# A change to a kernel

A Trainium2 kernel in raw Bass. Each change is traced through the code before it is run; then its result is given, and at the end why.

## The inputs

From the reference program:

~~~python
D_MODEL = 1024
BATCH = 1
SEQ = 1024
DEPTH = 1
DEC_BATCH = 8
DEC_SEQ = 8
PAST_LEN = 1024
PAGE_SIZE = 128
D_ATTN = D_MODEL // 2
D_SSM = D_MODEL - D_ATTN
H_A = 4
DV = D_ATTN // H_A
DQK = DV // 2
Q_BLOCK = 128
SSM_CH = 16
SSM_GROUPS = D_SSM // SSM_CH
SSM_P = 64
PEER_HEADS = 8
PEER_KEYS = 128
PEER_EXPERTS = PEER_KEYS * PEER_KEYS
PEER_TOPK = 16
PEER_DKEY = 256
PEER_DHALF = PEER_DKEY // 2
PEER_BLOCK = 128
ALPHA = (2.0 * DEPTH) ** 0.25
BETA = (8.0 * DEPTH) ** -0.25
EPS = 1e-5
MASK_VALUE = -1e30
kernel_name = "hymba_diffattn_s5_peer_step"
~~~

The reference program's inputs, by name, type and shape:

~~~text
x_prompt: float32 [1, 1024, 1024]
x_sample: float32 [8, 8, 1024]
cache_k: float32 [1, 80, 128, 4, 2, 64]
cache_v: float32 [1, 80, 128, 4, 128]
state_ssm_re: float32 [1, 8, 32, 64]
state_ssm_im: float32 [1, 8, 32, 64]
page_table: int32 [8, 8]
w_in: float32 [1, 1024, 2048]
lambda_q1: float32 [1, 64]
lambda_k1: float32 [1, 64]
lambda_q2: float32 [1, 64]
lambda_k2: float32 [1, 64]
attn_subln_g: float32 [1, 128]
ssm_lambda_re: float32 [1, 32, 64]
ssm_lambda_im: float32 [1, 32, 64]
ssm_log_dt: float32 [1, 32]
ssm_b_re: float32 [1, 32, 64, 16]
ssm_b_im: float32 [1, 32, 64, 16]
ssm_c_re: float32 [1, 32, 16, 64]
ssm_c_im: float32 [1, 32, 16, 64]
ssm_d: float32 [1, 32, 16]
ssm_w_glu: float32 [1, 512, 512]
ssm_b_glu: float32 [1, 512]
w_out: float32 [1, 1024, 1024]
ln1_g: float32 [1, 1024]
ln1_b: float32 [1, 1024]
peer_w_q: float32 [1, 1024, 2048]
peer_q_g: float32 [1, 256]
peer_sub_keys: float32 [1, 8, 2, 128, 128]
peer_u: float32 [1, 16384, 1024]
peer_v: float32 [1, 16384, 1024]
ln2_g: float32 [1, 1024]
ln2_b: float32 [1, 1024]
~~~

## The kernel

This version passes the check below. Parts that the changes do not touch are left out, as marked.

~~~python
import math
from contextlib import ExitStack
import numpy as np
import concourse.bass as bass
from concourse import mybir
from concourse.alu_op_type import AluOpType as ALU
F32 = mybir.dt.float32
I32 = mybir.dt.int32
U32 = mybir.dt.uint32
ACT = mybir.ActivationFunctionType
X = mybir.AxisListType.X
P = 128
DM = 1024
KC = DM // P
SEQ = 1024
NT = SEQ // P
DB, DS = 8, 8
SR = DB * DS
# ... lines 19 to 22 left out
DV = 128
G, C, SP_ = 32, 16, 64
GP = G // 2
L = 8
# ... lines 27 to 30 left out
EH = 8
TOP = 16
NK = EH * TOP
NKEY = 128
EPS = 1e-5
ALPHA = 2.0 ** 0.25
LAM_INIT = 0.8 - 0.6 * math.exp(0.0)
SLOPE = [2.0 ** (-8.0 * (h + 1) / H) for h in range(H)]
QSCALE = [DQ ** -0.5 / s for s in SLOPE]
MASKED = -1e34
LOW = -3.0e38
WB = SEQ - P
RING = 6
# ... lines 44 to 47 left out
class Steps:
    def __init__(self, eng, sem):
        self.eng, self.sem, self.n = eng, sem, 0
    def __call__(self, ins):
        self.n += 1
        ins.then_inc(self.sem, 1)
# ... lines 54 to 57 left out
def build(nc, a, o):
    top = ExitStack()
    with top:
        def alloc(ctx):
            def sb(name, shape, dt=F32):
                return ctx.enter_context(nc.sbuf_tensor(name, shape, dt))
            return sb
        sems = {}
        def sem(name):
            if name not in sems:
                sems[name] = top.enter_context(nc.semaphore(name))
            return sems[name]
        sb = alloc(top)
        ident = sb("ident", [P, P])
# ... lines 72 to 75 left out
        bank = [psum[:, i, :] for i in range(8)]
# ... lines 77 to 80 left out
        startup(nc, a, o, alloc, sem, ident, kT, vrows, neglam, bank, scr_q, scr_u, scr_y, scr_s)
        trunk(nc, a, o, alloc, sem, ident, kT, vrows, neglam, bank, psum, scr_q, scr_s)
def startup(nc, a, o, alloc, sem, ident, kT, vrows, neglam, bank, scr_q, scr_u, scr_y, scr_s):
    with ExitStack() as ctx:
        sb = alloc(ctx)
# ... lines 86 to 109 left out
        T = bigA[:, :].rearrange("p (g c) -> p g c", g=G)
# ... lines 111 to 125 left out
        CHUNK = [(0, 384), (384, 384), (768, TR - 768)]
        BLOCKS = [6, 7, 0, 1, 2, 3, 4, 5]
        U0, Q0, K_0, G0, V_0 = 0, 12, 24, 42, 62
        def rows_of(t):
            return P if t < NT else SR
# ... lines 131 to 134 left out
        with nc.Block() as block:
            @block.sync
            def _(sp):
# ... lines 138 to 163 left out
                for n in range(12):
                    q, c = divmod(n, 3)
                    t0, cols = CHUNK[c]
                    sp.wait_ge(sem("st_row"), n + 1)
                    sp.dma_start(scr_u[8 * q:8 * q + 8, :, :, t0 // L:(t0 + cols) // L].rearrange("g c j n -> (g c) j n"),
                                 st[:, n % 3, 0:cols].rearrange("p (j n) -> p j n", j=L)).then_inc(sem(f"st_out{n % 3}"), 16)
# ... lines 170 to 181 left out
                for n in range(12, 24):
                    h, c = divmod(n - 12, 3)
                    t0, cols = CHUNK[c]
                    sp.wait_ge(sem("st_row"), n + 1)
                    sp.dma_start(scr_q[:, h, t0:t0 + cols], st[:, n % 3, 0:cols]).then_inc(sem(f"st_out{n % 3}"), 16)
# ... lines 187 to 226 left out
            def _(pool):
                pool.memset(ident[:, :], 0.0).then_inc(sem("id0"), 1)
                pool.wait_ge(sem("id0"), 1)
                pool.affine_select(out=ident[:, :], in_=ident[:, :], compare_op=ALU.not_equal, fill=1.0,
                                   base=0, pattern=[[-1, P]], channel_multiplier=1).then_inc(sem("ident"), 1)
# ... lines 232 to 234 left out
            def _(pe):
# ... lines 236 to 239 left out
                def columns(n, i, q, c):
                    slot, name, value = w_slot(i)
                    t0, cols = CHUNK[c]
# ... lines 243 to 271 left out
                pe.wait_ge(sem("ident"), 1)
# ... lines 273 to 353 left out
            def _(act):
# ... lines 355 to 360 left out
                act.activation(s1[:, 3, :], prm[:, 2 * GP:3 * GP], ACT.Exp).then_inc(sem("ss_dt"), 1)
                act.wait_ge(sem("lam_dots"), 1)
                act.activation(lams[:, 2:4], lams[:, 0:2], ACT.Exp).then_inc(sem("lam_exp"), 1)
                act.wait_ge(sem("ss_arg"), 1)
                act.activation(s1[:, 5, :], s1[:, 4, :], ACT.Exp).then_inc(sem("ss_mag"), 1)
                act.wait_ge(sem("ss_arg"), 2)
                act.activation(s1[:, 8, :], s1[:, 7, :], ACT.Sin)
                act.activation(s1[:, 9, :], s1[:, 7, :], ACT.Sin, scale=0.5).then_inc(sem("ss_sin"), 1)
                def evict(n, u, scale):
                    q, c = divmod(u % 12, 3)
                    cols = CHUNK[c][1]
# ... lines 372 to 374 left out
                    if u < 12:
                        ins = act.activation(st[:, u % 3, 0:cols].rearrange("p (j n) -> p j n", j=L),
                                             bank[n % 4][:, 0:cols].rearrange("p (n j) -> p j n", j=L), ACT.Copy)
                    else:
                        ins = act.activation(st[:, u % 3, 0:cols], bank[n % 4][:, 0:cols], ACT.Copy, scale=scale)
                    ins.then_inc(sem("z_ev"), 1)
# ... lines 381 to 389 left out
                for i in range(GP):
                    act.wait_ge(sem("ss_Vps"), i + 1)
                    act.activation(V[:, :, i, :], bank[4 + i % 2][:, 0:2 * NC].rearrange("p (n c) -> p n c", n=2),
                                   ACT.Copy).then_inc(sem("ss_Vcopied"), 1)
# ... lines 394 to 403 left out
                for n in range(2 * (NT + 1)):
# ... lines 405 to 409 left out
                    act.activation(krow[:r, n % 3, :], bank[(K_0 + n) % 4][:r, 0:256], ACT.Copy).then_inc(sem("z_ev"), 1)
# ... lines 411 to 431 left out
            def _(dve):
# ... lines 433 to 451 left out
                for n in range(2):
                    step(dve.tensor_tensor_reduce(out=lamw[:, :], in0=lamv[:, 2 * n, :], in1=lamv[:, 2 * n + 1, :],
                                                  scale=1.0, scalar=0.0, op0=ALU.mult, op1=ALU.add,
# ... lines 455 to 616 left out
def trunk(nc, a, o, alloc, sem, ident, kT, vrows, neglam, bank, psum, scr_q, scr_s):
    with ExitStack() as ctx:
        sb = alloc(ctx)
        w_out = sb("w_out_sb", [P, KC, DM])
        keysT = sb("keysT", [P, 2 * EH, NKEY])
        wq = sb("wq", [P, 2, KC, 2 * NKEY])
        lng = sb("lng", [P, 4, DM])
# ... lines 624 to 627 left out
        oT = qT
        sT = sb("sT_t", [P, 4, P])
        E = sb("E", [P, 2 * SEQ])
        aT = sb("aT", [P, KC, P])
# ... lines 632 to 638 stand in the diff
        mv = sb("mv", [P, 2])
        bn2 = sb("bn2", [P, 2, 6])
        mv2 = sb("mv2", [P, 2])
        qh = sb("qh", [P, 2 * NKEY])
        qTh = sb("qTh", [P, 2, P])
        sc = sb("sc", [P, 2, 2 * NKEY])
        sc2 = sb("sc2", [P, 2 * NKEY])
        cand = sb("cand", [P, TOP * TOP])
        vt = sb("vt", [P, 2 * EH, TOP])
        it = sb("it", [P, 2 * EH, TOP], U32)
        itf = sb("itf", [P, 2 * EH, TOP])
        best = sb("best", [P, EH, TOP])
        pos = sb("pos", [P, EH, TOP], U32)
        pf = sb("pf", [P, NK])
        key = sb("key", [P, NK])
        gcur = sb("gcur", [P, 2, NK])
        icur = sb("icur", [P, 2, NK], U32)
        iot_i = sc2[:, 0:TOP].bitcast(I32)
        iot = sb("iot", [P, TOP])
        acts = sb("acts", [P, RING])
        ge = sb("ge", [P, RING])
        wge = sb("wge", [P, RING])
# ... lines 661 to 669 left out
        Kst = wq[:, :, :, :].rearrange("p s k n -> p s (k n)").rearrange("p s (g n) -> p s g n", n=DA)
        Ef = E[:, :]
# ... lines 672 to 678 left out
        def wait(eng, name, value):
            if value > 0:
                eng.wait_ge(sem(name), value)
        def steps(t):
            return NK if t < NT else NK // 2
        def rows_of(t):
# ... lines 685 to 690 stand in the diff
            for pg in range(4 * half, 4 * half + 4):
                page = sp.value_load(pages[0:1, PG * b + pg:PG * b + pg + 1], min_val=0, max_val=ku.shape[0] - 1)
                src, dst, name = (ku, Kst[:, pg // 4, pg % 4, :], f"s_K{half}") if kind == "k" else \
                    (vu, vrows[:, pg, :], "s_V")
                sp.dma_start(dst, src[bass.ds(page, 1), :, :].rearrange("g t n -> (g t) n")).then_inc(sem(name), 16)
        def sp_front(sp, t):
            wait(sp, "h_ready", 2 * t)
            rows = rows_of(t)
            sp.dma_start(qT[:, :, :rows], scr_q[:, :, t * P:t * P + rows]).then_inc(sem("q_in"), 16)
            sp.dma_start(sT[:, :, :rows], scr_s[:, :, t * P:t * P + rows]).then_inc(sem("sT_in"), 16)
            if t == NT:
                wait(sp, "pages_in", 16)
                wait(sp, "q_ps", EH * NT)
                sp_pages(sp, 0, "k", 0)
                sp_pages(sp, 0, "k", 1)
                for b in range(DB):
# ... lines 707 to 709 left out
                    if b == 0:
                        wait(sp, "topk_done", EH * NT)
# ... lines 712 to 718 left out
            sp.dma_start(x1[:, t % 2, :], a["x_all"][t * P:(t + 1) * P, :]).then_inc(sem("xin"), 16)
            if t == 0:
                sp.dma_start(w_out[:, :, :], a["w_out"][0].rearrange("(k p) n -> p k n", p=P)).then_inc(sem("w_out_in"), 16)
                for n, name in enumerate(("ln1_g", "ln1_b", "ln2_g", "ln2_b")):
# ... lines 723 to 744 stand in the diff
            if h == 0:
                wait(pe, "sc_ready", EH * t)
            wait(pe, "aT_ready", 4 * t + h)
            nk = P * (t + 1)
# ... lines 749 to 754 left out
        def pe_map_columns(pe, t, h):
            wait(pe, "map_ready", 4 * t + h + 1)
            nk = P * (t + 1)
            for j in range(t + 1):
                last = pe.transpose(bank[j // 4][:, j % 4 * P:(j % 4 + 1) * P], Ef[:, nk + j * P:nk + (j + 1) * P], ident[:, :])
# ... lines 760 to 786 left out
        def pe_sample_map(pe, b):
# ... lines 788 to 790 left out
            pe.transpose(bank[1][0:DS, 0:64], Ef[0:64, SEQ:SEQ + DS], ident[0:64, 0:64]).then_inc(sem("s_PTps"), 1)
# ... lines 792 to 802 left out
        def pe_output(pe, t, r):
            rows = rows_of(t)
            if r == 3:
                wait(pe, "on_ready", t + 1)
                for h in range(H):
                    last = pe.transpose(bank[5][:, h * P:h * P + rows], Ef[:rows, h * P:(h + 1) * P], ident[:rows, :rows])
                last.then_inc(sem("oT_ps"), 1)
            if r in (5, 6):
                wait(pe, "oT_ready", t + 1)
                wait(pe, "sT_in", 16 * t + 16)
                wait(pe, "w_out_in", 16)
                e = r - 5
                for k in range(KC):
                    cols = (oT if k < 4 else sT)[:, k % 4, :rows]
                    last = pe.matmul(bank[e][:rows, :], cols, w_out[:, k, 512 * e:512 * e + 512],
                                     start=k == 0, stop=k == KC - 1)
                last.then_inc(sem("h_ready"), 1)
            if r == 13:
                wait(pe, "x1_ready", t + 1)
                for k in range(KC):
                    last = pe.transpose(bank[2 + k // 4][:, k % 4 * P:k % 4 * P + rows], x1[:rows, t % 2, k * P:(k + 1) * P],
                                        ident[:rows, :rows])
                last.then_inc(sem("x1T_ps"), 1)
        def pe_head(pe, t, e, r):
            n = EH * t + e
            rows = rows_of(t)
            if r == 0:
                if e == 0:
                    wait(pe, "x1T_ready", t + 1)
                wait(pe, f"wq_in{e % 2}", 64 * t + 16 * (e // 2) + 16)
                wait(pe, "q_copied", n)
                for k in range(KC):
                    last = pe.matmul(bank[4][:rows, 0:2 * NKEY], aT[:, k, :rows], wq[:, e % 2, k, :], start=k == 0, stop=k == KC - 1)
                last.then_inc(sem("q_ps"), 1)
            if r == 2:
                wait(pe, "q_copied", n + 1)
                for c in range(2):
                    last = pe.transpose(bank[5][:, c * P:c * P + rows], qh[:rows, c * NKEY:(c + 1) * NKEY], ident[:rows, :rows])
                last.then_inc(sem("qT_ps"), 1)
            if r == 4:
                wait(pe, "sc_ready", n)
# ... lines 844 to 855 stand in the diff
                    if r == 8:
                        pe_map_columns(pe, t, h)
# ... lines 858 to 864 stand in the diff
                    pe_sample_sum(pe, b - 1)
                if b < DB:
                    if r < 4:
                        pe_sample_keys(pe, b, r)
                    if r in (4, 5):
# ... lines 870 to 888 stand in the diff
            if r == 4:
                wait(act, "max_ready", 4 * t + h + 1)
                for c in range(2):
                    last = act.activation(Ef[:, c * nk:(c + 1) * nk], Ef[:, c * nk:(c + 1) * nk], ACT.Exp,
                                          bias=small[:, 2 + c:3 + c], accum_out=small[:, 4 + c:5 + c])
                last.then_inc(sem("exp_ready"), 1)
            if r == 9:
                wait(act, "aT_ps", 4 * t + h + 1)
                for j in range(0, t + 1, 4):
                    n = min(4, t + 1 - j)
                    last = act.activation(aT[:, j:j + n, :].rearrange("p k t -> p (k t)"), bank[j // 4][:, 0:n * P], ACT.Copy)
                last.then_inc(sem("aT_ready"), 1)
        def act_sample(act, b, r):
            if b < DB and r < 4:
                for pg in (2 * r, 2 * r + 1):
                    if pg == 0:
                        wait(act, "s_scores", b)
                    wait(act, "s_KTps", 8 * b + pg + 1)
                    act.activation(kT[:, :, pg * P:(pg + 1) * P], bank[(3, 5)[pg % 2]][:, :].rearrange("p (h t) -> p h t", h=H),
                                   ACT.Copy).then_inc(sem("s_KT"), 1)
            if 1 <= b <= DB and r == 0:
                wait(act, "s_max", b)
                act.activation(Ef[0:64, 0:SEQ + DS], Ef[0:64, 0:SEQ + DS], ACT.Exp, bias=small[0:64, 2:3],
                               accum_out=small[0:64, 4:5]).then_inc(sem("s_exp"), 1)
            if 1 <= b <= DB and r == 1:
                wait(act, "s_PTps", b)
                act.activation(aT[:, :, 0:64], bank[0][:, :].rearrange("p (g r) -> p g r", g=PG), ACT.Copy)
                act.activation(PTn[:, :], bank[1][0:DS, 0:64], ACT.Copy).then_inc(sem("s_PT"), 1)
        def act_output(act, t, r):
            rows = rows_of(t)
            if r == 1:
                wait(act, "ss_ready", t + 1)
                act.activation(small[:rows, 12:16], small[:rows, 8:12], ACT.Sqrt).then_inc(sem("sr_ready"), 1)
            if r == 10:
                wait(act, "var_ready", t + 1)
                act.activation(small[:rows, 17:18], small[:rows, 16:17], ACT.Sqrt).then_inc(sem("sd_ready"), 1)
            if r == 14:
                wait(act, "x1T_ps", t + 1)
                for e in range(2):
                    last = act.activation(aT[:, 4 * e:4 * e + 4, :rows],
                                          bank[2 + e][:, :].rearrange("p (k t) -> p k t", k=4)[:, :, :rows], ACT.Copy)
                last.then_inc(sem("x1T_ready"), 1)
        def act_head(act, t, e, r):
            n = EH * t + e
            rows = rows_of(t)
            if r == 1:
                wait(act, "q_ps", n + 1)
                act.activation(qh[:rows, :], bank[4][:rows, 0:2 * NKEY], ACT.Square, accum_out=small[:rows, 24 + e:25 + e])\
                   .then_inc(sem("q_sq"), 1)
                wait(act, "q_sq", n + 1)
                act.activation(qh[:rows, :], bank[4][:rows, 0:2 * NKEY], ACT.Copy).then_inc(sem("q_copied"), 1)
            if r == 3:
                wait(act, "qT_ps", n + 1)
                act.activation(qTh[:, :, :rows], bank[5][:, 0:2 * P].rearrange("p (c t) -> p c t", c=2)[:, :, :rows], ACT.Copy)\
                   .then_inc(sem("qT_ready"), 1)
            if r == 5:
# ... lines 945 to 980 stand in the diff
                wait(act, "var2_ready", t + 1)
                rows = rows_of(t)
                act.activation(small[:rows, 19:20], small[:rows, 18:19], ACT.Sqrt).then_inc(sem("sd2_ready"), 1)
            if part == 1:
                wait(act, "y_ready", t + 1)
                dst = y_prompt[t * P:(t + 1) * P, :] if t < NT else y_sample
                act.dma_start(dst, x1[:rows_of(t), t % 2, :]).then_inc(sem("y_out3"), 16)
        def dve_attention(dve, step, t, h, r):
            nk = P * (t + 1)
            if r in (2, 3):
# ... lines 991 to 993 left out
                step(dve.tensor_tensor_reduce(out=Ef[:, c * nk:(c + 1) * nk], in0=S2(c, nk), in1=bias[:, SEQ - nk:SEQ],
                                              scale=SLOPE[h], scalar=LOW, op0=ALU.add, op1=ALU.max,
                                              accum_out=small[:, c:c + 1]))
                if c:
                    dve.tensor_scalar(small[:, 2:4], small[:, 0:2], -1.0, None, ALU.mult).then_inc(sem("max_ready"), 1)
# ... lines 999 to 1003 left out
            if r == 7:
                dve.scalar_tensor_tensor(out=Ef[:, nk:2 * nk], in0=Ef[:, nk:2 * nk], scalar=small[:, 7:8], in1=Ef[:, 0:nk],
                                         op0=ALU.mult, op1=ALU.add).then_inc(sem("map_ready"), 1)
# ... lines 1007 to 1013 left out
        def dve_sample(dve, step, b, r):
            if b < DB and r == 0:
                wait(dve, "q_in", 16 * NT + 16)
                wait(dve, "s_scores", b)
                flat = qbd[:, :, :].rearrange("p h r -> p (h r)")
                for c in range(2):
                    for h in range(H):
                        last = dve.tensor_copy(flat[64 * c:64 * c + 64, 80 * h + DS * c:80 * h + DS * c + DS],
                                               qT[64 * c:64 * c + 64, h, DS * b:DS * b + DS])
                last.then_inc(sem("s_qbd"), 1)
            if b < DB and r == 5:
                wait(dve, "s_acc", b)
                wait(dve, "s_scores", b + 1)
                S = psum[0:64, 0:3, :].rearrange("p b n -> p (b n)")[:, 0:SEQ + DS]
                step(dve.tensor_tensor(Ef[0:64, 0:SEQ + DS], S, bias[0:64, :], ALU.add))
                step(dve.tensor_scalar(Ef[0:64, 0:SEQ + DS], Ef[0:64, 0:SEQ + DS], rowc[:, 1:2], None, ALU.mult))
                step(dve.reduce_max(small[0:64, 0:1], Ef[0:64, 0:SEQ + DS], X))
                dve.tensor_scalar(small[0:64, 2:3], small[0:64, 0:1], -1.0, None, ALU.mult).then_inc(sem("s_max"), 1)
            if 1 <= b <= DB and r == 1:
                wait(dve, "s_exp", b)
                step(dve.reciprocal(small[0:64, 6:7], small[0:64, 4:5]))
                step(dve.tensor_scalar(small[0:64, 6:7], small[0:64, 6:7], rowc[:, 2:3], None, ALU.mult))
                step(dve.tensor_scalar(wm[:, 0:H], headm[:, :], small[0:64, 6:7], None, ALU.mult))
            if 1 <= b <= DB and r == 3:
                wait(dve, "s_O", b)
                dve.tensor_tensor(Ef[0:64, SEQ + 16:SEQ + 16 + DA].rearrange("p (h v) -> p h v", h=H),
                                  bank[2][0:64, :].rearrange("p (h v) -> p h v", h=H),
                                  wm[:, 0:H].rearrange("p (h u) -> p h u", u=1).broadcast_to((64, H, DV)), ALU.mult)\
                   .then_inc(sem("s_Om"), 1)
        def layer_norm(dve, step, x, rows, gain, stats, agg, col, var_sem, sd_sem, n, part):
            if part == 0:
                for e in range(2):
                    ins = dve.bn_stats(stats[:rows, e, :], x[:rows, 512 * e:512 * e + 512])
                step(ins)
                step(dve.bn_aggr(agg[:rows, :], stats[:rows, :, :].rearrange("p a b -> p (a b)")))
                dve.tensor_scalar(small[:rows, col:col + 1], agg[:rows, 1:2], EPS, None, ALU.add).then_inc(sem(var_sem), 1)
# ... lines 1050 to 1058 left out
        def dve_output(dve, step, t, r):
            rows = rows_of(t)
            x = x1[:, t % 2, :]
            if r == 0:
                if t < NT:
                    wait(dve, "o_ready", 4 * t + 4)
                else:
                    wait(dve, "s_acc", DB)
                step(dve.tensor_copy(Ef[:rows, 0:DA], bank[4][:rows, :]))
                step(dve.tensor_tensor(Ef[:rows, DA:2 * DA], Ef[:rows, 0:DA], Ef[:rows, 0:DA], ALU.mult))
                step(dve.reduce_sum(small[:rows, 8:12], Ef[:rows, DA:2 * DA].rearrange("p (h v) -> p h v", h=H), X))
                dve.tensor_scalar(small[:rows, 8:12], small[:rows, 8:12], 1.0 / DV, EPS, ALU.mult, ALU.add)\
                   .then_inc(sem("ss_ready"), 1)
            if r == 2:
                wait(dve, "sr_ready", t + 1)
                step(dve.reciprocal(small[:rows, 12:16], small[:rows, 12:16]))
                for h in range(H):
                    ins = dve.scalar_tensor_tensor(out=Ef[:rows, h * DV:(h + 1) * DV], in0=Ef[:rows, h * DV:(h + 1) * DV],
                                                   scalar=small[:rows, 12 + h:13 + h], in1=subg[:rows, :],
                                                   op0=ALU.mult, op1=ALU.mult)
                ins.then_inc(sem("on_ready"), 1)
            if r == 4:
                wait(dve, "oT_ps", t + 1)
                dve.tensor_copy(oT[:, :, :rows], bank[5][:, :].rearrange("p (h t) -> p h t", h=H)[:, :, :rows])\
                   .then_inc(sem("oT_ready"), 1)
            if r == 9:
                wait(dve, "xin", 16 * t + 16)
                wait(dve, "h_ready", 2 * t + 2)
                for e in range(2):
                    ins = dve.scalar_tensor_tensor(out=x[:rows, 512 * e:512 * e + 512], in0=x[:rows, 512 * e:512 * e + 512],
                                                   scalar=ALPHA, in1=bank[e][:rows, :], op0=ALU.mult, op1=ALU.add)
                step(ins)
            if r in (10, 11, 12):
                ins = layer_norm(dve, step, x, rows, 0, bn, mv, 16, "var_ready", "sd_ready", t + 1, r - 10)
                if r == 12:
                    ins.then_inc(sem("x1_ready"), 1)
# ... lines 1095 to 1100 left out
        def dve_head(dve, step, t, e, r):
            rows = rows_of(t)
            if r in (6, 7):
                c = r - 6
                wait(dve, "sc_ready", EH * t + e + 1)
                dve_topk(dve, step, sc[:rows, e % 2, c * NKEY:(c + 1) * NKEY], sc2[:rows, 0:NKEY],
                         vt[:rows, 2 * e + c, :], it[:rows, 2 * e + c, :])
                if c:
                    dve.sem_inc(sem("topk_done"), 1)
            if r == 8:
                cv = cand[:rows, :].rearrange("p (i j) -> p i j", i=TOP)
                step(dve.tensor_tensor(cv, vt[:rows, 2 * e, :].rearrange("p (i u) -> p i u", u=1).broadcast_to((rows, TOP, TOP)),
                                       vt[:rows, 2 * e + 1, :].rearrange("p (u j) -> p u j", u=1).broadcast_to((rows, TOP, TOP)),
# ... lines 1114 to 1172 stand in the diff
            wait(dve, "dot_done", n)
            dve.tensor_tensor_reduce(out=junk[:, :], in0=UV[:, n % RING, 0:DM], in1=x1[:, t % 2, :], scale=1.0,
# ... lines 1175 to 1188 stand in the diff
            if part == 2:
                ins.then_inc(sem("y_ready"), 1)
        AT = 12
# ... lines 1192 to 1206 stand in the diff
                sp.dma_start(pages[:, :], a["page_table"].rearrange("(o b) g -> o (b g)", o=1)).then_inc(sem("pages_in"), 16)
                sp.dma_start(keysT[:, :, :], a["peer_keys"]).then_inc(sem("keys_in"), 16)
                with nc.allow_non_contiguous_dma(reason="1 KB in all"):
                    sp.dma_start(gk[:, :], a["peer_q_g"][0].rearrange("(c d) -> d c", c=2)).then_inc(sem("keys_in"), 16)
                sp.dma_start(subg[:, :], a["attn_subln_g"][0, :].partition_broadcast(P)).then_inc(sem("keys_in"), 16)
                for t in range(NT + 1):
                    sp_front(sp, t)
                sp_spread(sp)
                sp.wait_ge(sem("y_out3"), 16 * (NT + 1))
            @block.gpsimd
            def _(pool):
                pool.iota(Ef[:, 0:SEQ].bitcast(I32), [[1, SEQ]], base=P - SEQ, channel_multiplier=-1).then_inc(sem("iota"), 1)
                pool.iota(iot_i, [[1, TOP]], base=0, channel_multiplier=0).then_inc(sem("iota"), 1)
                pool.iota(rowi[:, :], [[0, 2]], base=0, channel_multiplier=1).then_inc(sem("iota"), 1)
                pool.memset(qbd[:, :, :], 0.0).then_inc(sem("iota"), 1)
                for t in range(NT + 1):
                    for k in range(steps(t)):
# ... lines 1224 to 1246 stand in the diff
                act_finish(act, NT, 1)
            @block.vector
            def _(dve):
                step = Steps(dve, sem("dve_step3"))
                dve.wait_ge(sem("keys_in"), 48)
                dve.wait_ge(sem("iota"), 4)
                step(dve.tensor_copy(bias[:, 0:SEQ], Ef[:, 0:SEQ].bitcast(I32)))
                step(dve.tensor_scalar(Ef[:, 0:SEQ], bias[:, 0:SEQ], 0.0, MASKED, ALU.is_gt, ALU.mult))
                step(dve.tensor_tensor(bias[:, 0:SEQ], bias[:, 0:SEQ], Ef[:, 0:SEQ], ALU.add))
                step(dve.tensor_copy(iot[:, :], iot_i))
                step(dve.tensor_tensor(id2[:, :], ident[:, 0:SR], ident[:, SR:P], ALU.add))
                step(dve.tensor_scalar(subg[:, :], subg[:, :], 1.0 - LAM_INIT, None, ALU.mult))
                for c in range(2):
                    ins = dve.tensor_scalar(keysT[:, :, :].rearrange("p (e c) n -> p c e n", c=2)[:, c, :, :],
                                            keysT[:, :, :].rearrange("p (e c) n -> p c e n", c=2)[:, c, :, :],
                                            gk[:, c:c + 1], None, ALU.mult)
                step(ins)
# ... lines 1264 to 1269 left out
                step(dve.tensor_tensor(rowc[:, 6:7], rf, q, ALU.subtract))
                step(dve.tensor_scalar(rowc[:, 6:7], rowc[:, 6:7], float(SEQ - P - PAST), None, ALU.add))
                step(dve.tensor_scalar(mw, neglam[0:64, :], -1.0, None, ALU.add))
                step(dve.tensor_scalar(mw, mw, cf, 1.0, ALU.mult, ALU.add))
                step(dve.tensor_scalar(headm[:, :], iot[0:64, 0:H], hf, None, ALU.is_equal))
                step(dve.tensor_scalar(slope, headm[:, 0:1], SLOPE[0], None, ALU.mult))
                for h in range(1, H):
                    step(dve.scalar_tensor_tensor(out=slope, in0=headm[:, h:h + 1], scalar=SLOPE[h], in1=slope,
# ... lines 1278 to 1292 stand in the diff
                for part in range(3):
                    dve_finish(dve, step, NT, part)
_INS = ["x_all", "x_T", "cache_k", "cache_v", "page_table", "w_in", "lambdas", "attn_subln_g", "ssm_prm", "ssm_d",
        "ssm_w_glu", "ssm_b_glu", "w_out", "ln1_g", "ln1_b", "peer_w_q", "peer_q_g", "peer_keys", "peer_uv",
        "ln2_g", "ln2_b"]
_OUTS = [(1, SEQ, DM), (DB, DS, DM), (1, 1, SEQ, H, 2, DQ), (1, 1, SEQ, H, DV), (1, 1, G, SP_), (1, 1, G, SP_),
         (1, DB, DS, H, 2, DQ), (1, DB, DS, H, DV), (1, DB, G, SP_), (1, DB, G, SP_)]
def kernel(**inputs):
# ... lines 1301 to 1311 left out
    cols = [data.pop(f"ssm_lambda_{n}")[0].reshape(GP, P).T for n in ("re", "im")]
# ... lines 1313 to 1326 left out
    arrays, ins = {}, {}
    for n in _INS:
        arrays[f"in_{n}"] = data[n]
        ins[n] = nc.dram_tensor(f"in_{n}", data[n].shape, _mybir.dt.from_np(data[n].dtype), kind="ExternalInput").ap()
# ... lines 1331 to 1335 left out
~~~

## The check

Each version is built for the chip and then run in the instruction-level simulator with its race detector on. The run must end, and the outputs must be finite and agree with the reference within bounds. A version can fail by a data race, a semaphore race, a deadlock, NaN or inf, wrong values, a read of memory that it has not written, or a refusal by the build. The simulator fills memory that was never written with NaN and refuses most reads of bytes that still belong to an earlier tile.

## Change 1, to the kernel above

~~~diff
--- before.py
+++ after.py
@@ -632,7 +632,7 @@
         x1 = sb("x1", [P, 2, DM])
         junk = sb("junk", [P, DM], mybir.dt.bfloat16)
         UV = sb("UV", [P, RING, 2 * DM])
-        D = sb("D", [P, RING, P])
+        D = sb("D", [P, RING, SR])
         id2 = sb("id2", [P, SR])
         small = sb("small", [P, 64])
         bn = sb("bn", [P, 2, 6])
@@ -685,6 +685,15 @@
             return P if t < NT else SR
         def number(t, k):
             return NK * t + k
+        def order(t):
+            return range(EH) if t < NT else (0, 4, 1, 5, 2, 6, 3, 7)
+        def groups(t):
+            return ((0, 1), (1, 3), (3, 8)) if t < NT else ((0, 2), (2, 4), (4, 8))
+        def group_of(t, k):
+            p = k // TOP if t < NT else 2 * (k // TOP)
+            return next(g for g, (p0, p1) in enumerate(groups(t)) if p < p1)
+        def column(t, k):
+            return k if t < NT else 2 * (k - k % TOP) + k % TOP
         def landed(n):
             return f"uv_in{n % RING}", 16 * (n // RING + 1)
         def sp_pages(sp, b, kind, half):
@@ -723,22 +732,24 @@
                     sp.dma_start(lng[:, n, :], a[name][0, :].partition_broadcast(P)).then_inc(sem("ln_in"), 16)
             for e in range(EH):
                 wait(sp, "q_ps", 8 * t + e - 1)
-                sp.dma_start(wq[:, e % 2, :, :], a["peer_w_q"][e]).then_inc(sem(f"wq_in{e % 2}"), 16)
+                sp.dma_start(wq[:, e % 2, :, :], a["peer_w_q"][order(t)[e]]).then_inc(sem(f"wq_in{e % 2}"), 16)
         def sp_spread(sp):
             wait(sp, "x1_ready", NT + 1)
             sp.dma_start(x1[SR:P, NT % 2, :], x1[0:SR, NT % 2, :]).then_inc(sem("spread"), 16)
-            wait(sp, "cur_ready", NT + 1)
-            sp.dma_start(icur[SR:P, NT % 2, 0:NK // 2], icur[0:SR, NT % 2, NK // 2:NK]).then_inc(sem("spread"), 16)
-            sp.dma_start(gcur[SR:P, NT % 2, 0:NK // 2], gcur[0:SR, NT % 2, NK // 2:NK]).then_inc(sem("spread"), 16)
+            for g, (p0, p1) in enumerate(groups(NT)):
+                wait(sp, "cur_ready", 3 * NT + g + 1)
+                for cur in (icur, gcur):
+                    pairs = cur[:, NT % 2, TOP * p0:TOP * p1].rearrange("p (q s k) -> p s q k", s=2, k=TOP)
+                    sp.dma_start(pairs[SR:P, 0, :, :], pairs[0:SR, 1, :, :]).then_inc(sem("spread"), 16)
         def pool_gather(pool, t, k):
             n = number(t, k)
-            if k == 0:
-                wait(pool, "cur_ready", t + 1)
-                if t == NT:
-                    wait(pool, "spread", 48)
+            g = group_of(t, k)
+            wait(pool, "cur_ready", 3 * t + g + 1)
+            if t == NT:
+                wait(pool, "spread", 16 + 32 * (g + 1))
             wait(pool, "vsum_done", n - RING + 1)
             pool.indirect_dma_start(out=UV[:, n % RING, :], out_offset=None, in_=table,
-                                    in_offset=bass.IndirectOffsetOnAxis(ap=icur[:, t % 2, k:k + 1], axis=0))\
+                                    in_offset=bass.IndirectOffsetOnAxis(ap=icur[:, t % 2, column(t, k):column(t, k) + 1], axis=0))\
                 .then_inc(sem(f"uv_in{n % RING}"), 16)
         def pe_scores(pe, t, h):
             wait(pe, "q_in", 16 * t + 16)
@@ -844,12 +855,12 @@
                 wait(pe, "qT_ready", n + 1)
                 wait(pe, "keys_ready", 1)
                 for c in range(2):
-                    last = pe.matmul(bank[0][:rows, c * NKEY:(c + 1) * NKEY], qTh[:, c, :rows], keysT[:, 2 * e + c, :],
+                    last = pe.matmul(bank[0][:rows, c * NKEY:(c + 1) * NKEY], qTh[:, c, :rows], keysT[:, 2 * order(t)[e] + c, :],
                                      start=True, stop=True)
                 last.then_inc(sem("sc_ps"), 1)
-        def pe_front(pe, t, k):
+        def pe_front(pe, t, f):
             if t < NT:
-                h, r = divmod(k, AT)
+                h, r = divmod(f, AT)
                 if h < H:
                     if r == 0:
                         pe_scores(pe, t, h)
@@ -858,7 +869,7 @@
                     if r == 10:
                         pe_values(pe, t, h)
             else:
-                b, r = divmod(k, ST)
+                b, r = divmod(f, ST)
                 if 1 <= b <= DB and r == 2:
                     pe_sample_values(pe, b - 1)
                 if 1 <= b <= DB and r == 4:
@@ -870,19 +881,21 @@
                         pe_sample_scores(pe, b, r - 4)
                 if 1 <= b <= DB and r == 1:
                     pe_sample_map(pe, b - 1)
-            pe_output(pe, t, k - base(t))
-            for e, r in heads_at(t, k):
+            pe_output(pe, t, f - base(t))
+            for e, r in heads_at(t, f):
                 pe_head(pe, t, e, r)
         def pe_expert(pe, t, k):
             n = number(t, k)
-            rows = rows_of(t)
             if k == 0:
                 wait(pe, "sum_read", t)
             pe.wait_ge(sem(landed(n)[0]), landed(n)[1])
             wait(pe, "diag_done", n + 1)
             for e in range(2):
-                ins = pe.matmul(bank[6 + e][:rows, :], D[:, n % RING, :rows], UV[:, n % RING, DM + 512 * e:DM + 512 * e + 512],
-                                start=k == 0, stop=k == steps(t) - 1)
+                for r in range(2):
+                    q = 64 * (e ^ r)
+                    ins = pe.matmul(bank[6 + r][q:q + 64, :], D[64 * r:64 * r + 64, n % RING, :],
+                                    UV[64 * r:64 * r + 64, n % RING, DM + 512 * e:DM + 512 * e + 512],
+                                    start=k == 0, stop=k == steps(t) - 1)
             ins.then_inc(sem("vsum_done"), 1)
         def act_attention(act, t, h, r):
             nk = P * (t + 1)
@@ -945,36 +958,38 @@
                 wait(act, "sc_ps", n + 1)
                 wait(act, "topk_done", n - 1)
                 act.activation(sc[:rows, e % 2, :], bank[0][:rows, 0:2 * NKEY], ACT.Copy).then_inc(sem("sc_ready"), 1)
-        def act_combine(act, t, r):
+        def act_combine(act, t, g, r):
             rows = rows_of(t)
+            p0, p1 = groups(t)[g]
             if r == 1:
-                wait(act, "qs_ready", t + 1)
-                act.activation(small[:rows, 40:48], small[:rows, 32:40], ACT.Sqrt).then_inc(sem("qr_ready"), 1)
+                wait(act, "qs_ready", 3 * t + g + 1)
+                act.activation(small[:rows, 40 + p0:40 + p1], small[:rows, 32 + p0:32 + p1], ACT.Sqrt).then_inc(sem("qr_ready"), 1)
             if r == 3:
-                wait(act, "lg_ready", t + 1)
-                act.activation(gcur[:rows, t % 2, :].rearrange("p (e k) -> p e k", e=EH), best[:rows, :, :], ACT.Exp).then_inc(sem("ex_ready"), 1)
-        def act_front(act, t, k):
+                wait(act, "lg_ready", 3 * t + g + 1)
+                act.activation(gcur[:rows, t % 2, TOP * p0:TOP * p1].rearrange("p (e k) -> p e k", k=TOP), best[:rows, p0:p1, :],
+                               ACT.Exp).then_inc(sem("ex_ready"), 1)
+        def act_front(act, t, f):
             if t < NT:
-                h, r = divmod(k, AT)
+                h, r = divmod(f, AT)
                 if h < H:
                     act_attention(act, t, h, r)
             else:
-                act_sample(act, *divmod(k, ST))
-            act_output(act, t, k - base(t))
-            for e, r in heads_at(t, k):
+                act_sample(act, *divmod(f, ST))
+            act_output(act, t, f - base(t))
+            for e, r in heads_at(t, f):
                 act_head(act, t, e, r)
-            act_combine(act, t, k - combine_at(t))
+            for g in range(3):
+                act_combine(act, t, g, f - combine_at(t, g))
         def act_expert(act, t, k):
             n = number(t, k)
             j = n % RING
-            rows = rows_of(t)
             wait(act, "dot_done", n + 1)
             act.activation(ge[:, j:j + 1], acts[:, j:j + 1], ACT.Gelu).then_inc(sem("gelu_done"), 1)
             wait(act, "gelu_done", n + 1)
-            act.activation(wge[:, j:j + 1], ge[:, j:j + 1], ACT.Copy, scale=gcur[:, t % 2, k:k + 1])\
+            act.activation(wge[:, j:j + 1], ge[:, j:j + 1], ACT.Copy, scale=gcur[:, t % 2, column(t, k):column(t, k) + 1])\
                .then_inc(sem("gated"), 1)
             wait(act, "gated", n + 1)
-            act.activation(D[:, j, :rows], ident[:, :] if rows == P else id2[:, :], ACT.Copy, scale=wge[:, j:j + 1])\
+            act.activation(D[:, j, :], id2[:, :], ACT.Copy, scale=wge[:, j:j + 1])\
                .then_inc(sem("diag_done"), 1)
         def act_finish(act, t, part):
             if part == 0:
@@ -1114,59 +1129,65 @@
                                        ALU.add))
             if r == 9:
                 dve_topk(dve, step, cand[:rows, :], sc2[:rows, :], best[:rows, e, :], pos[:rows, e, :])
-        def dve_combine(dve, step, t, r):
+        def dve_combine(dve, step, t, g, r):
             rows = rows_of(t)
-            eq = Ef[:rows, 0:NK * TOP].rearrange("p (e k i) -> p e k i", e=EH, k=TOP)
+            p0, p1 = groups(t)[g]
+            ng = p1 - p0
+            cols = slice(TOP * p0, TOP * p1)
+            eq = Ef[:rows, 0:ng * TOP * TOP].rearrange("p (e k i) -> p e k i", e=ng, k=TOP)
+            scale = small[:rows, 40 + p0:40 + p1]
+            top = small[:rows, 48 + p0:48 + p1]
+            def wide(v):
+                return v.rearrange("p (e u) -> p e u", u=1).broadcast_to((rows, ng, TOP))
             if r == 0:
-                wait(dve, "q_copied", EH * t + EH)
-                dve.tensor_scalar(small[:rows, 32:40], small[:rows, 24:32], 1.0 / (2 * NKEY), EPS, ALU.mult, ALU.add)\
-                   .then_inc(sem("qs_ready"), 1)
-                step(dve.tensor_copy(itf[:rows, :, :], it[:rows, :, :]))
+                wait(dve, "q_copied", EH * t + p1)
+                dve.tensor_scalar(small[:rows, 32 + p0:32 + p1], small[:rows, 24 + p0:24 + p1], 1.0 / (2 * NKEY), EPS,
+                                  ALU.mult, ALU.add).then_inc(sem("qs_ready"), 1)
+                step(dve.tensor_copy(itf[:rows, 2 * p0:2 * p1, :], it[:rows, 2 * p0:2 * p1, :]))
             if r == 2:
-                wait(dve, "qr_ready", t + 1)
-                step(dve.reciprocal(small[:rows, 40:48], small[:rows, 40:48]))
-                step(dve.tensor_copy(small[:rows, 48:56], best[:rows, :, 0]))
-                step(dve.tensor_tensor(best[:rows, :, :], best[:rows, :, :],
-                                       small[:rows, 48:56].rearrange("p (e u) -> p e u", u=1).broadcast_to((rows, EH, TOP)), ALU.subtract))
-                dve.tensor_tensor(best[:rows, :, :], best[:rows, :, :],
-                                  small[:rows, 40:48].rearrange("p (e u) -> p e u", u=1).broadcast_to((rows, EH, TOP)), ALU.mult)\
+                wait(dve, "qr_ready", 3 * t + g + 1)
+                step(dve.reciprocal(scale, scale))
+                step(dve.tensor_copy(top, best[:rows, p0:p1, 0]))
+                step(dve.tensor_tensor(best[:rows, p0:p1, :], best[:rows, p0:p1, :], wide(top), ALU.subtract))
+                dve.tensor_tensor(best[:rows, p0:p1, :], best[:rows, p0:p1, :], wide(scale), ALU.mult)\
                    .then_inc(sem("lg_ready"), 1)
             for c, (op, n) in enumerate(((ALU.logical_shift_right, 4), (ALU.bitwise_and, 15))):
-                if r == 3 + 3 * c:
-                    step(dve.tensor_scalar(icur[:rows, t % 2, :], pos[:rows, :, :].rearrange("p e k -> p (e k)"), n, None, op))
-                    step(dve.tensor_copy(pf[:rows, :], icur[:rows, t % 2, :]))
-                    step(dve.tensor_tensor(eq, pf[:rows, :].rearrange("p (e k u) -> p e k u", e=EH, u=1).broadcast_to((rows, EH, TOP, TOP)),
-                                           iot[:rows, :].rearrange("p (a b i) -> p a b i", a=1, b=1).broadcast_to((rows, EH, TOP, TOP)),
+                if r == 2 * c:
+                    step(dve.tensor_scalar(icur[:rows, t % 2, cols], pos[:rows, p0:p1, :].rearrange("p e k -> p (e k)"), n, None, op))
+                    step(dve.tensor_copy(pf[:rows, cols], icur[:rows, t % 2, cols]))
+                    step(dve.tensor_tensor(eq, pf[:rows, cols].rearrange("p (e k u) -> p e k u", e=ng, u=1)
+                                           .broadcast_to((rows, ng, TOP, TOP)),
+                                           iot[:rows, :].rearrange("p (a b i) -> p a b i", a=1, b=1).broadcast_to((rows, ng, TOP, TOP)),
                                            ALU.is_equal))
-                if r == 4 + 3 * c:
-                    keys = itf[:rows, :, :].rearrange("p (e c) i -> p e c i", c=2)[:, :, c:c + 1, :].broadcast_to((rows, EH, TOP, TOP))
+                if r == 2 * c + 1:
+                    keys = itf[:rows, 2 * p0:2 * p1, :].rearrange("p (e c) i -> p e c i", c=2)[:, :, c:c + 1, :]\
+                        .broadcast_to((rows, ng, TOP, TOP))
                     step(dve.tensor_tensor(eq, eq, keys, ALU.mult))
-                if r == 5 + 3 * c:
-                    step(dve.reduce_sum((key, pf)[c][:rows, :], eq, X))
-            if r == 9:
-                step(dve.scalar_tensor_tensor(out=key[:rows, :], in0=key[:rows, :], scalar=float(NKEY), in1=pf[:rows, :],
+                    step(dve.reduce_sum((key, pf)[c][:rows, cols], eq, X))
+            if r == 4:
+                step(dve.scalar_tensor_tensor(out=key[:rows, cols], in0=key[:rows, cols], scalar=float(NKEY), in1=pf[:rows, cols],
                                               op0=ALU.mult, op1=ALU.add))
-                wait(dve, "ex_ready", t + 1)
-                gates = gcur[:rows, t % 2, :].rearrange("p (e k) -> p e k", e=EH)
-                step(dve.reduce_sum(small[:rows, 48:56], gates, X))
-                step(dve.reciprocal(small[:rows, 48:56], small[:rows, 48:56]))
-                step(dve.tensor_tensor(gates, gates,
-                                       small[:rows, 48:56].rearrange("p (e u) -> p e u", u=1).broadcast_to((rows, EH, TOP)), ALU.mult))
-                step(dve.tensor_copy(icur[:rows, t % 2, :], key[:rows, :]))
+                wait(dve, "ex_ready", 3 * t + g + 1)
+                gates = gcur[:rows, t % 2, cols].rearrange("p (e k) -> p e k", e=ng)
+                step(dve.reduce_sum(top, gates, X))
+                step(dve.reciprocal(top, top))
+                step(dve.tensor_tensor(gates, gates, wide(top), ALU.mult))
+                step(dve.tensor_copy(icur[:rows, t % 2, cols], key[:rows, cols]))
                 dve.sem_inc(sem("cur_ready"), 1)
-        def dve_front(dve, step, t, k):
+        def dve_front(dve, step, t, f):
             if t < NT:
-                h, r = divmod(k, AT)
+                h, r = divmod(f, AT)
                 if h < H:
                     dve_attention(dve, step, t, h, r)
             else:
-                if k == 0:
+                if f == 0:
                     dve_sample_setup(dve, step)
-                dve_sample(dve, step, *divmod(k, ST))
-            dve_output(dve, step, t, k - base(t))
-            for e, r in heads_at(t, k):
+                dve_sample(dve, step, *divmod(f, ST))
+            dve_output(dve, step, t, f - base(t))
+            for e, r in heads_at(t, f):
                 dve_head(dve, step, t, e, r)
-            dve_combine(dve, step, t, k - combine_at(t))
+            for g in range(3):
+                dve_combine(dve, step, t, g, f - combine_at(t, g))
         def dve_expert(dve, t, k):
             n = number(t, k)
             dve.wait_ge(sem(landed(n)[0]), landed(n)[1])
@@ -1175,14 +1196,17 @@
                                      scalar=0.0, op0=ALU.mult, op1=ALU.add, accum_out=acts[:, n % RING:n % RING + 1])\
                .then_inc(sem("dot_done"), 1)
         def dve_sum(dve, step, t):
-            rows = rows_of(t)
-            x = x1[:rows, t % 2, :]
+            x = x1[:, t % 2, :]
             wait(dve, "vsum_done", number(t, steps(t)))
             wait(dve, "dot_done", number(t, steps(t)))
+            halves = ((0, 0), (1, 1)) if t < NT else ((0, 0), (0, 1))
             for e in range(2):
-                ins = dve.scalar_tensor_tensor(out=x[:, 512 * e:512 * e + 512], in0=x[:, 512 * e:512 * e + 512],
-                                               scalar=ALPHA, in1=bank[6 + e][:rows, :], op0=ALU.mult, op1=ALU.add)
-            step(ins)
+                for d, r in halves:
+                    q = 64 * (e ^ r)
+                    out = x[64 * d:64 * d + 64, 512 * e:512 * e + 512]
+                    scale = ALPHA if t < NT or r == 0 else 1.0
+                    step(dve.scalar_tensor_tensor(out=out, in0=out, scalar=scale, in1=bank[6 + r][q:q + 64, :],
+                                                  op0=ALU.mult, op1=ALU.add))
             dve.sem_inc(sem("sum_read"), 1)
         def dve_finish(dve, step, t, part):
             ins = layer_norm(dve, step, x1[:, t % 2, :], rows_of(t), 2, bn2, mv2, 18, "var2_ready", "sd2_ready", t + 1, part)
@@ -1192,15 +1216,17 @@
         ST = 6
         def base(t):
             return 4 * AT if t < NT else ST * DB + 6
-        def spacing(t):
-            return 6 if t < NT else 5
-        def heads_at(t, k):
-            start = base(t) + 15
-            return [(e, k - start - spacing(t) * e) for e in range(EH) if 0 <= k - start - spacing(t) * e < 10]
-        def combine_at(t):
-            return base(t) + 15 + spacing(t) * (EH - 1) + 10
-        def front_end(t):
-            return combine_at(t) + 10
+        def heads_from(t, e):
+            return base(t) + 15 + (5 if t < NT else 4) * e
+        def heads_at(t, f):
+            return [(e, f - heads_from(t, e)) for e in range(EH) if 0 <= f - heads_from(t, e) < 10]
+        def combine_at(t, g):
+            return heads_from(t, groups(t)[g][1] - 1) + 10
+        def lead(t):
+            return combine_at(t, 0) + 5
+        def fronts(t, k):
+            own = [(t, lead(t) + k)]
+            return own + [(t + 1, k - NK + lead(t + 1))] if t < NT and k >= NK - lead(t + 1) else own
         with nc.Block() as block:
             @block.sync
             def _(sp):
@@ -1224,23 +1250,22 @@
                         pool_gather(pool, t, k)
             @block.tensor
             def _(pe):
-                for k in range(front_end(0)):
-                    pe_front(pe, 0, k)
-                for t in range(NT):
-                    for k in range(NK):
-                        pe_front(pe, t + 1, k)
+                for f in range(lead(0)):
+                    pe_front(pe, 0, f)
+                for t in range(NT + 1):
+                    for k in range(steps(t)):
+                        for u, f in fronts(t, k):
+                            pe_front(pe, u, f)
                         pe_expert(pe, t, k)
-                for k in range(NK // 2):
-                    pe_expert(pe, NT, k)
             @block.scalar
             def _(act):
-                for k in range(front_end(0)):
-                    act_front(act, 0, k)
+                for f in range(lead(0)):
+                    act_front(act, 0, f)
                 for t in range(NT + 1):
                     for k in range(steps(t)):
                         act_expert(act, t, k)
-                        if t < NT:
-                            act_front(act, t + 1, k)
+                        for u, f in fronts(t, k):
+                            act_front(act, u, f)
                         if t and k in (4, 7):
                             act_finish(act, t - 1, (k - 4) // 3)
                 act_finish(act, NT, 0)
@@ -1278,15 +1303,15 @@
                                                   op0=ALU.mult, op1=ALU.add))
                 step(dve.memset(sel[:, :], 0.0))
                 step(dve.tensor_scalar(sel[:, 56:56 + DS], iot[0:64, 0:DS], q, None, ALU.is_equal))
-                for k in range(front_end(0)):
-                    dve_front(dve, step, 0, k)
+                for f in range(lead(0)):
+                    dve_front(dve, step, 0, f)
                 for t in range(NT + 1):
                     for k in range(steps(t)):
                         if t and k == 2:
                             dve_sum(dve, step, t - 1)
                         dve_expert(dve, t, k)
-                        if t < NT:
-                            dve_front(dve, step, t + 1, k)
+                        for u, f in fronts(t, k):
+                            dve_front(dve, step, u, f)
                         if t and k in (3, 5, 6):
                             dve_finish(dve, step, t - 1, (3, 5, 6).index(k))
                 dve_sum(dve, step, NT)
~~~

### Trace

1. Hunks in order.
- `D` shrinks to [P, RING, SR] = [128, 6, 64].
- New helpers `order`, `groups`, `group_of`, `column`.
- `sp_front`: `wq` loaded in `order(t)`. `sp_spread`: per group, waits `cur_ready` 3·8+g+1, two DMAs on `spread`. `pool_gather`: per-group waits on `cur_ready` and `spread`, offset column `column(t,k)`.
- `pe_head`: keys by `order(t)`. `pe_expert`: four 64×64 matmuls, row tile r into bank 6+r, partitions q = 64·(e^r).
- `act_combine`, `dve_combine`: three groups; `qs_ready`, `qr_ready`, `lg_ready`, `ex_ready`, `cur_ready` count 3 per tile; `eq` in `Ef`. `act_expert`: always `id2`.
- `dve_sum`: reads 64-partition halves of banks 6, 7.
- Schedule: `heads_from`, `combine_at(t,g)`, `lead`, `fronts`; main loops on PE, ACT, DVE.

2. Schedule numbers. For t<8: base 48, heads start at 63+5e, combine_at = 73, 83, 108, lead 78. For t=8: base 54, heads at 69+4e, combine_at = 83, 91, 107, lead 88. Own front f = lead+k. Next front starts at k = 128−78 = 50 (f=0), or k = 40 for t=7. The own tail of tile t ends at f=112, k=34, so the two fronts do not overlap. For t=8 the groups finish at f=87 (t=7, k=127), f=95 (k=7), f=111 (k=23).

3. Deadlock on `cur_ready`? For t<8, group 0 ends at f=77, the previous tile's k=127; gather k=0 needs 3t+1, given. Group 1 ends at f=87, k=9; needed from k=16. Gather 16 also needs `vsum_done` ≥ n−5, that is expert 10. DVE emits group 1 after expert 9, which needs only gathers ≤ 9. Group 2 ends at k=34, needed at k=48. For t=8, `group_of`: k<16 → p=0 → g0; k<32 → p=2 → g1; else g2. Increments at k=7 and k=23 come before needs at 16 and 32. Pool blocks at k=16 only after issuing gathers up to 15, so experts up to 9 can run. No cycle here.

4. SP order. `sp_front(8)` ends with the `wq` loop: e=7 waits `q_ps` ≥ 8·8+7−1 = 70, i.e. head e=5 done. Only after that does `sp_spread(sp)` run. Head 5 of t=8 starts at f = 69+20 = 89, which is own k=1 on PE. PE order: k=0: `pe_front(8,88)`, `pe_expert(8,0)`; k=1: `pe_front(8,89)`.
`q_ps` count: head e increments to 64+e+1. Head 4 (f=85) gives 69; head 5 gives 70. So SP's load of e=7 waits on PE at f=89.

5. Question: can PE reach f=89? Before it stands `pe_expert(pe, 8, 0)`, with `pe.wait_ge(sem(landed(n)[0]), landed(n)[1])` for n = 1024. That gather is issued in `pool_gather(pool, 8, 0)` after `wait(pool, "spread", 16 + 32 * (g + 1))` = 48. `spread` is incremented only in `sp_spread`, which the SP block calls after the loop: `for t in range(NT + 1): sp_front(sp, t)` then `sp_spread(sp)`. The chain:
- SP waits `q_ps` ≥ 70 in `sp_front(8)`.
- `q_ps` reaches 70 only at PE f=89, `pe_head(8,5,0)`.
- PE is held at `pe_expert(8,0)`, issued before f=89, waiting for gather 1024.
- Pool waits `spread` ≥ 48.
- `spread` needs SP past `sp_front(8)`.
Checking the count again: `heads_from(8,5)` = 54+15+4·5 = 89; `lead(8)` = `heads_from(8,1)`+10+5 = 73+15 = 88. f=87 is emitted at t=7, k=127 (127−128+88). f=88 at t=8 k=0, f=89 at k=1. At most 64+5 = 69 increments exist when PE blocks. The wait for e=6 is `q_ps` ≥ 69, met; the wait for e=7 is 70, not met. `ST = 6` and `base` are printed; other increments of `q_ps` do not appear in the printed lines. The cycle is closed on every schedule, provided the run gets there. The old code ran all fronts of tile 8 during tile 7, so this wait was met before the experts of tile 8.

6. Faults that could come earlier, tiles 0 to 7. SP for t<8: `sp_front(t+1)` begins after e=7 of tile t is loaded (q_ps 8t+6, head 5 at f=88, k=10); PE needs no SP work from t+1 for that. `x1` load for tile t+1 overwrites slot (t+1)%2, last stored by `act_finish(t−1,1)`; its wait stands in the left-out lines 712 to 718.

7. PE heads with spacing 5. Head e r=4 waits `sc_ready` ≥ n, from ACT head e−1 r=5 at f one earlier for spacing 5 (start+5 versus start+9): met. Spacing 4: head e r=4 at start_{e−1}+8, met. Bank 4 rewrite waits `q_copied` n. Bank 5 at head e+1 r=2 versus ACT read of head e r=3: PE waited `qT_ready` at r=4 of head e, at an earlier f. ACT r=5 waits `topk_done` n−1, from DVE head e−2 r=7, earlier in f. These close.

8. `Ef` as `eq`. Group 0 writes `Ef` at f=73; PE last read it in `pe_output` r=3, and DVE waited `oT_ps` at r=4. Group 2's last `eq` use is f=111 (k=33); the next attention writes `Ef` on DVE at k≥52, later on the same queue behind `step`. Bank 0, for t<7: next scores at k=50 versus ACT's read at head 7; `if h == 0: wait(pe, "sc_ready", EH * t)` closes it. `aT` and `wq`: `sp_front(8)` waits `q_ps` ≥ 64 before pages go into `Kst`.

9. `dve_combine` ordering. r=0 now reads `pos[:, p0:p1]`, written by head p1−1 r=9 at f one earlier, same engine; the inside of `dve_topk` is left out. r=2 rewrites `best` after `qr_ready`; ACT Exp at r=3 waits `lg_ready`. `icur` slot t%2 is used as scratch at f=73 while Pool gathers read slot (t−1)%2. Gathers of tile t−2 are long finished via DVE's `landed` waits. Group 1 writes columns 16:48 while gathers read column k<16: disjoint. `gcur` similarly by columns.

10. `pe_expert` PSUM. Row tile r writes only bank 6+r, so in `pe_expert` two row tiles never share a bank; by the Trainium skill's PSUM page, different row tiles may not access the same bank at the same time. In each bank e=0 and e=1 land on partitions q=0 or 64, different quadrants, so each `start` clears only its own bits. `id2[p, m]` is 1 at m = p mod 64, so half r is a 64×64 diagonal. `dve_sum` reads `bank[6 + r][q:q + 64]` with `out` at 64·d; one input is PSUM, one SBUF, so the start-partition comparison of two SBUF inputs does not apply. Whether the builder accepts this offset is not shown in the printed lines. DVE read versus PE writes: `sum_read` at k=0 and `vsum_done` order them. DVE at k=2 runs `dve_sum(t−1)` after `dve_expert` k=0,1, which need only gathers and `dot_done`.

11. `spread` semaphore: several DMAs share it, but Pool's wait of 48 against later groups cannot be reached, given step 5.

12. Ranking. A build refusal of the 64×64 tiles or the offset PSUM operand is possible but not shown. A race in tiles 0 to 7 was not found in the printed lines. The cycle of step 5, SP on `q_ps` ≥ 70, PE on gather 1024, Pool on `spread` ≥ 48, is certain on every schedule. The forecast is a deadlock at the first expert step of tile 8.

Verdict before the run: it deadlocks (chance of passing: 3 in 100).

### Result

The version deadlocked.

~~~text
DeadlockException: Deadlock detected!
simulate(): machine quiescent with 15 timeline(s) still parked — deadlock:
  Core 0: PL waits for SP, SP waits for PE, PE waits for DVE, DVE waits for PL.
  Core 0: PL is stuck at I-9641 (EventSemaphore, just before kernel.py:751): spread (Sem177) is 0 and must be >= 48. SP I-4508 (DMACopy, kernel.py:738) 
~~~

## Trying a fix

Step 5 found this cycle. Pool's `spread` 0 against 48 is its gather 1024; "SP waits for PE" is `q_ps` ≥ 70. PE's link to DVE fits `sum_read` ≥ 8, behind gather 1024. The SP text is cut. Group 0 must be spread before the e=7 load.

~~~diff
--- before.py
+++ after.py
@@ -732,14 +732,17 @@
                     sp.dma_start(lng[:, n, :], a[name][0, :].partition_broadcast(P)).then_inc(sem("ln_in"), 16)
             for e in range(EH):
+                if t == NT and e == EH - 1:
+                    sp_spread(sp, 0)
                 wait(sp, "q_ps", 8 * t + e - 1)
                 sp.dma_start(wq[:, e % 2, :, :], a["peer_w_q"][order(t)[e]]).then_inc(sem(f"wq_in{e % 2}"), 16)
-        def sp_spread(sp):
-            wait(sp, "x1_ready", NT + 1)
-            sp.dma_start(x1[SR:P, NT % 2, :], x1[0:SR, NT % 2, :]).then_inc(sem("spread"), 16)
-            for g, (p0, p1) in enumerate(groups(NT)):
-                wait(sp, "cur_ready", 3 * NT + g + 1)
-                for cur in (icur, gcur):
-                    pairs = cur[:, NT % 2, TOP * p0:TOP * p1].rearrange("p (q s k) -> p s q k", s=2, k=TOP)
-                    sp.dma_start(pairs[SR:P, 0, :, :], pairs[0:SR, 1, :, :]).then_inc(sem("spread"), 16)
+        def sp_spread(sp, g):
+            if g == 0:
+                wait(sp, "x1_ready", NT + 1)
+                sp.dma_start(x1[SR:P, NT % 2, :], x1[0:SR, NT % 2, :]).then_inc(sem("spread"), 16)
+            p0, p1 = groups(NT)[g]
+            wait(sp, "cur_ready", 3 * NT + g + 1)
+            for cur in (icur, gcur):
+                pairs = cur[:, NT % 2, TOP * p0:TOP * p1].rearrange("p (q s k) -> p s q k", s=2, k=TOP)
+                sp.dma_start(pairs[SR:P, 0, :, :], pairs[0:SR, 1, :, :]).then_inc(sem("spread"), 16)
         def pool_gather(pool, t, k):
             n = number(t, k)
@@ -1238,5 +1241,6 @@
                 for t in range(NT + 1):
                     sp_front(sp, t)
-                sp_spread(sp)
+                for g in (1, 2):
+                    sp_spread(sp, g)
                 sp.wait_ge(sem("y_out3"), 16 * (NT + 1))
             @block.gpsimd
~~~

Group 0 finishes at f=87, before any expert of tile 8, and needs only the first `wq` loads, so `spread` reaches 48 without `q_ps` 70. The e=7 load then follows head 5 at k=1, and head 7 needs it at k=9. Groups 1 and 2 are spread later; their increments follow gathers that already passed the lower wait, so the shared semaphore stays ordered. The remaining risk is that tile 8's expert steps and final sum had never run and may hide a second fault. Chance of passing: 86 in 100.

The patched version passed the check.

The run confirms that the deadlock is gone and that tile 8 then runs to correct outputs; the patched version was not run on a chip. The patch cures the fault. It gives up none of the groups, fronts or matmuls, and the new waits before load e=7 are met before `q_ps` ≥ 70 could be. By the code, spreading group 0 between loads e=5 and e=6 would serve too; no run tested that.

## Why change 1 failed

The rule comes from the code: an engine cannot pass an unmet wait, so a DMA queued behind one must not be what that wait's increment depends on. Before the change `sp_spread` stood in the same place, but every front of tile 8 ran during tile 7. A chip would hang too (not run): the Trainium skill, "Debugging Trainium Hangs", names unsatisfiable semaphore waits as a cause.

The trace in hindsight. Steps 4 and 5 decided it, and their numbers recount. Steps 5 and 12 named the wrong wait on PE: it stops at `sum_read` ≥ 8, before it reaches the wait for gather 1024, and DVE is the engine held on that gather, in `dve_expert(dve, 8, 0)`; its `dve_sum` for tile 7 comes only at k=2. The cycle still closes at Pool. Step 3's "No cycle here" covered `cur_ready` alone and omitted the `spread` wait. Step 7 has a slip without effect: ACT's `sc_ready` for head e−1 comes four values of f before PE's wait (start+5 against start+9), not one. Step 8's k≥52 for the next write of `Ef` does not hold for t=7, whose next front starts at k=40: `dve_sample` writes `Ef` at f=5, which is k=45. That is still after k=33 on the same queue.

Steps 6 and 9 rested on left-out lines (the `x1` load wait, `dve_topk`). The patched version keeps the 64×64 matmuls and the offset PSUM operand, so the build doubt of step 10 is settled. Its simulator pass also found no race in tiles 0 to 7 or on the shared `spread` of step 11.

To carry over. When a change moves part of a tile's front work to after its first consumer step, take each wait left on an in-order DMA-issuing queue and check that its increment does not depend, through any other engine's waits, on a DMA queued behind that wait.
